# A change to a kernel

A Trainium2 kernel in raw Bass. Each change is traced through the code before it is run; then its result is given, and at the end why.

## The inputs

From the reference program:

~~~python
D_MODEL = 1024
BATCH = 1
SEQ = 512
DEPTH = 1
POOL_WINDOWS = (2, 4, 8, 16)
POOL_GROUPS = len(POOL_WINDOWS)
POOL_GROUP_W = 128
POOL_W = POOL_GROUPS * POOL_GROUP_W
N_HEADS = 8
HEAD_DIM = 64
N_KV_GROUPS = 2
HEADS_PER_GROUP = N_HEADS // N_KV_GROUPS
ATTN_W = N_HEADS * HEAD_DIM
KV_W = N_KV_GROUPS * HEAD_DIM
N_KV_SLOTS = 6
N_NSA_BRANCHES = 3
CMP_BLOCK = 32
CMP_STRIDE = 16
CMP_HIDDEN = 128
SEL_BLOCK = 64
N_SELECT = 16
WINDOW = 512
QUERY_CHUNK = 16
ROPE_THETA = 500000.0
ROT_DIM = HEAD_DIM // 4
N_MERGE = 2
D_FF = 2816
CONV_WIDTH = 3
IN_W = POOL_W + ATTN_W + N_KV_SLOTS * KV_W + N_HEADS * N_NSA_BRANCHES + N_MERGE * D_MODEL
RMS_EPS = 1e-6
NEG_INF = -1e30
SEL_FORCE = 1e9
DEPTH_2 = 2
MIX_WIDTH = D_MODEL
CONV_A_WIDTH = MIX_WIDTH // 4
DIFF_WIDTH = MIX_WIDTH // 2
CONF_WIDTH = MIX_WIDTH - CONV_A_WIDTH - DIFF_WIDTH
N_DIFF_HEADS = 4
DIFF_HEAD_DIM = DIFF_WIDTH // (2 * N_DIFF_HEADS)
DIFF_V_DIM = 2 * DIFF_HEAD_DIM
SHORT_CONV_K = 3
CONF_CONV_K = 31
def setup_inputs(seed=0):
    out = dict(first_inputs(seed))
    for name, value in second_inputs(seed + 1).items():
        if name != "x":
            out[name + "_2"] = value
    return out
def setup_inputs(seed=0):
    import zlib
    import numpy as np
    out = dict(_drawn_inputs(seed))
    spreads = {}
    factors = {'q_norm_g': 8.0,
     'k_norm_g': 8.0,
     'conv_b': 7.972,
     'glu_b_2': 8.0,
     'conf_dw_b_2': 4.279,
     'conf_ln_g_2': 21.213,
     'conf_ln_b_2': 22.175,
     'lam_k1_2': 5.535,
     'lam_k2_2': 8.0,
     'diff_subln_g_2': 5.237,
     'ffn_norm_g_2': 3.651,
     'final_norm_g_2': 7.992}
    for name, (base, spread) in spreads.items():
        noise = np.random.default_rng([zlib.crc32(name.encode()), seed]).standard_normal(out[name].shape)
        drawn = base * np.exp(spread * noise) if base else spread * noise
        out[name] = jnp.asarray(drawn.astype(out[name].dtype))
    for name, factor in factors.items():
        out[name] = (out[name] * factor).astype(out[name].dtype)
    return out
~~~

## The kernel

This version passes the check below. Parts that the changes do not touch are left out, as marked.

~~~python
from contextlib import ExitStack
import numpy as np
import concourse.bass as bass
from concourse import mybir
ALU = mybir.AluOpType
ACT = mybir.ActivationFunctionType
AX = mybir.AxisListType
F32 = mybir.dt.float32
F32R = mybir.dt.float32r
BF16 = mybir.dt.bfloat16
I32 = mybir.dt.int32
P = 128
S = 512
NT = S // P
D = 1024
KD = D // P
FF = 2816
KF = FF // P
CB = 8
DOWN_CHUNKS = -(-KF // CB)
N_CMP = (S - 32) // 16 + 1
LAYERS = 2
EPS = 1e-6
# ... lines 24 to 40 left out
C = {}
# ... lines 42 to 44 left out
    C[_name] = _at
    _at += _n
NC = _at
T_IN, N_IN = 15, 15
T_MIX, N_MIX = 3 * KD, 4 * KD
T_OUT = KD
T_UP = 2 * KF
# ... lines 52 to 55 left out
T_LAYER = T_LIN + T_OUT + T_UP + T_DOWN
N_LAYER = T_LIN + T_OUT + T_UP + KD
T_ALL = T_BLOCK1 + LAYERS * T_LAYER
assert T_LAYER % 2 == 0 and N_LAYER % 2 == 0
U_BLOCK1, U_LAYER = 9, 8
NU = 16
class Count:
    def __init__(self, const, terms=()):
        self.const, self.terms = const, tuple(terms)
    def __add__(self, n):
        return Count(self.const + n, self.terms)
    def loop(self, reg, step):
        return Count(self.const, self.terms + ((reg, step),))
    def half(self):
        assert all(s % 2 == 0 for _, s in self.terms)
        return Count(self.const // 2, [(r, s // 2) for r, s in self.terms])
    def even(self):
        assert all(s % 2 == 0 for _, s in self.terms)
        return self.const % 2
    def value(self, times=1):
        v = self.const * times
        for r, s in self.terms:
            v = r * (s * times) + v
        return v
    def low(self):
        return self.const
def wait(eng, sem, count, times=1):
    if count.low() > 0:
        eng.wait_ge(sem, count.value(times))
def build(nc, x, positions, positions2, weights, par1, par2, consts, masks, w1, w2, pool_w, out):
    ctx = ExitStack()
    with ctx:
# ... lines 88 to 96 left out
        def sem(name):
            return ctx.enter_context(nc.semaphore(name))
        xs = sb("xs", [P, KD, S])
# ... lines 100 to 102 left out
        wh = sb("wh", [P, 2, CB * P], F32R)
        wl = sb("wl", [P, 2, CB * P], F32R)
        cst = sb("cst", [P, NC])
        msk = sb("msk", [P, 2 * P + 256], BF16)
        pr1 = sb("pr1", [P, NP1])
        pr2 = sb("pr2", [P, LAYERS * NP2])
        par = sb("par", [P, NP2])
        cos = sb("cos", [P, S])
        sin = sb("sin", [P, S])
        cos2 = sb("cos2", [P, S])
        sin2 = sb("sin2", [P, S])
# ... lines 114 to 119 left out
        def big(name, unit, shape, dt=F32):
            size = int(np.prod(shape[1:])) * 4
            assert unit * UNIT + size <= 44 * UNIT, name
            return at(name, shape, dt, BIG + unit * UNIT)
# ... lines 124 to 129 left out
        pairs = sb("pairs", [P, S])
        assert top[0] <= nc.sbuf_usable_end, (top[0], nc.sbuf_usable_end)
        ident = cst[:, C["ident"]:C["ident"] + P]
        rot1 = cst[:, C["rot1"]:C["rot1"] + P]
# ... lines 134 to 136 left out
        halves = cst[:, C["halves"]:C["halves"] + 2]
# ... lines 138 to 140 left out
        def c1(name, i=0):
            return pr1[:, P1[name] + i:P1[name] + i + 1]
# ... lines 143 to 162 left out
        kcf = small2[:, 224:256]
        vcf = small2[:, 256:288]
        kct = small2[:, 288:320]
        csq = small2[:, 320:352]
        cyn = small2[:, 352:384]
        ctm = small2[:, 384:416]
        hid = small2[:, 416:480].rearrange("p (g n) -> p g n", g=2)
        kvraw = big("kvraw", 0, [P, 2, S])
        kk = big("kk", 2, [P, 2, S])
        vt = big("vt", 4, [P, 2, NT, P])
        qall = big("qall", 6, [P, 4, S])
        qcur = big("qcur", 10, [P, S])
        cmp_p = big("cmp_p", 11, [P, 8, 32])
# ... lines 176 to 183 stand in the diff
        pol = big("pol", 32, [P, 4, S], F32R)
        nh = big("nh", 36, [P, 4, S], F32R)
# ... lines 186 to 188 left out
        hh = big("hh", 0, [P, KF, S], F32R)
        hl = big("hl", KF, [P, KF, S], F32R)
# ... lines 191 to 199 left out
        lvc = big("lvc", 23, [P, NT, P])
        lp = big("lp", 24, [P, 2, 2, S])
        lpt = big("lpt", 28, [P, NT, S])
        lo_ = big("lo_", 32, [P, 4, S])
        ca = big("ca", 36, [P, 2, S])
        cg = big("cg", 38, [P, 2, S])
        yh = big("yh", 13, [P, KD, S], F32R)
        yl = big("yl", 21, [P, KD, S], F32R)
        posi = big("posi", 0, [P, S], I32)
        posf = big("posf", 1, [P, S])
# ... lines 210 to 229 stand in the diff
        tile_out = sem("tile_out")
        xh_ready = sem("xh_ready")
        xl_ready = sem("xl_ready")
        stat_ready = sem("stat_ready")
        root_ready = sem("root_ready")
        recip_ready = sem("recip_ready")
        bc_ready = sem("bc_ready")
        bc_read = sem("bc_read")
        sq_ready = sem("sq_ready")
        rot_in = sem("rot_in")
        rot_ready = sem("rot_ready")
        rot_read = sem("rot_read")
        tr_ready = sem("tr_ready")
        tr_read = sem("tr_read")
        sine_done = sem("sine_done")
# ... lines 245 to 254 left out
        R = ready
        block = ctx.enter_context(nc.Block())
        def cols(start, n):
            return slice(start, start + n) if isinstance(start, int) else bass.ds(start, n)
        def raw_slot(t):
            v = t.value()
            return raw[:, cols((v % 4) * (CB * P), CB * P)]
# ... lines 262 to 279 stand in the diff
                    sp.wait_ge(lo_ready, t - 3)
                sp.dma_start(raw[:, (t % 4) * CB * P:(t % 4 + 1) * CB * P], weights[source])\
# ... lines 282 to 295 stand in the diff
                    src = weights[bass.ds(chunk, 1), :, :].rearrange("o p c -> (o p) c")
# ... lines 297 to 303 stand in the diff
                sp.dma_start(out[m], ybuf[:, m % 2, :]).then_inc(stored[m % 2], 16)
            for i in range(2):
                sp.wait_ge(stored[i], 16 * (KD // 2))
        @block.gpsimd
        def _(pool):
            def rest(t):
                v = t.value()
                two = cols((v % 2) * (CB * P), CB * P)
# ... lines 312 to 315 left out
            with pool.Fori(0, T_ALL + 2) as t:
                rest(Count(0).loop(t, 1))
        @block.tensor
        def _(pe):
            mm = pe.matmul
            def tile(t, n, kh, kl, blocks=CB, blk0=0, first=True, last=True, count=True, feed=None, mid=None):
                s, b = t.even(), G[n.even()]
                if first:
# ... lines 324 to 339 stand in the diff
                if count:
                    i.then_inc(chunk_done, 1)
            def xk(t, n, feed=None, mid=None):
                tile(t, n, lambda k: xh[:, k, :], lambda k: xl[:, k, :], feed=feed, mid=mid)
            def stats(u, src, cols_, n=P, per=1, tiles=NT, start=lambda i: True):
                for i in range(tiles):
                    lists = src(i)
                    for a, s_ in enumerate(lists):
                        x_ = mm(STAT[0:n, per * i:per * (i + 1)], s_, cols_, start=a == 0, stop=a == len(lists) - 1)
                x_.then_inc(stat_ready, 1)
            def spread(u, src, n=P, tiles=NT, width=S):
                pe.wait_ge(recip_ready, (u + 1).value())
                wait(pe, bc_read, u)
# ... lines 353 to 363 stand in the diff
            pool_of = {11: 0, 12: 1, 13: 2, 14: 3}
            def head_stats(n):
                u = Count(norm_of[n])
                pe.wait_ge(sq_ready, norm_of[n])
                wait(pe, root_ready, u)
                stats(u, lambda i: [sq[:, 0, i * P:(i + 1) * P]], halves, per=2)
            def head_spread(n):
                spread(Count(norm_of[n]), lambda i: pairs[:, i * P:(i + 1) * P])
            def rotate(n):
                pe.wait_ge(rot_in, rot_of[n] + 1)
                if rot_of[n]:
                    pe.wait_ge(rot_read, rot_of[n])
                mm(ROT[:, :], rot1, tmp[:, rot_of[n] % 2, :], start=True, stop=True).then_inc(rot_ready, 1)
            def turn(n):
                pe.wait_ge(tile_out, n + 1)
                if tr_of[n]:
                    pe.wait_ge(tr_read, tr_of[n])
                for i in range(NT):
                    x_ = pe.transpose(TR[:, i * P:(i + 1) * P], ybuf[:, n % 2, i * P:(i + 1) * P], ident)
                x_.then_inc(tr_ready, 1)
            def pool_mix(g):
# ... lines 385 to 440 stand in the diff
            TB = [STAT, BC]
            pe.wait_ge(tile_out, N_IN)
            pe.wait_ge(R["pool_lo"], 4)
            with pe.Fori(0, 4) as j:
# ... lines 445 to 448 left out
                for g in range(2):
                    s = (TR, OUT)[g]
                    mm(s[:, 0:P], identb, cmp_mask[:, g * P:(g + 1) * P], start=True, stop=False)
                    for i in range(NT):
                        x_ = mm(s[:, i * 32:(i + 1) * 32], qcur[g * 64:(g + 1) * 64, i * P:(i + 1) * P],
# ... lines 454 to 501 left out
            tb, nb = Count(T_IN), Count(N_IN)
            with pe.Fori(0, KD // 2) as r:
                for m in range(2):
                    t, n = (tb + 3 * m).loop(r, 6), (nb + 4 * m).loop(r, 8)
                    xk(t, n)
                    xk(t + 1, n + 1)
                    tile(t + 2, n + 2, lambda k: poh[:, k, :], lambda k: pol[:, k, :], blocks=4, count=False)
                    tile(t + 2, n + 3, lambda k: nh[:, k, :], lambda k: nl[:, k, :], blocks=4, blk0=4)
            def out_and_ffn(tb, nb, ysrc, y_ready, u, feed):
                with pe.Fori(0, KD // 2) as r:
                    pe.wait_ge(y_ready[0], y_ready[1].value())
                    for m in range(2):
# ... lines 514 to 522 stand in the diff
                tb, nb = tb + T_UP, nb + T_UP
# ... lines 524 to 533 stand in the diff
            tb, nb = out_and_ffn(Count(T_IN + T_MIX), Count(N_IN + N_MIX), (mh, ml), (R["mix_lo"], Count(KD)),
                                 Count(8), Count(KD))
            down(tb, nb, Count(KF))
            with pe.Fori(0, LAYERS) as l:
                T = Count(T_BLOCK1).loop(l, T_LAYER)
                N = Count(N_BLOCK1).loop(l, N_LAYER)
                U0 = Count(U_BLOCK1).loop(l, U_LAYER)
                feed = Count(2 * KD).loop(l, 2 * KD)
                L1 = Count(1).loop(l, 1)
                def lam_sum():
                    pe.wait_ge(R["lam_in"], L1.value())
                    mm(POOLB[:, 0:2], ones, lamp, start=True, stop=True).then_inc(R["lam_psum"], 1)
                TRL = Count(3).loop(l, 4)
                def turn_v(i):
                    pe.wait_ge(tile_out, (N + (10 + i + 1)).value())
                    pe.wait_ge(tr_read, (TRL + i).value())
                    for c in range(NT):
                        x_ = pe.transpose(TR[:, c * P:(c + 1) * P], ybuf[:, (10 + i) % 2, c * P:(c + 1) * P], ident)
                    x_.then_inc(tr_ready, 1)
                RO = Count(7).loop(l, 8)
                def rotate_l(i):
                    pe.wait_ge(tile_out, (N + (14 + i + 1)).value())
# ... lines 556 to 570 stand in the diff
                    pe.wait_ge(tile_out, (N + T_LIN).value())
                    pe.wait_ge(rot_read, (RO + 8).value())
# ... lines 573 to 586 left out
                    def turn_l(i):
# ... lines 588 to 590 left out
                        for c in range(i + 1):
                            x_ = pe.transpose(TB[i % 2][:, c * P:(c + 1) * P], lp[:, i % 2, 0, c * P:(c + 1) * P], ident)
# ... lines 593 to 600 left out
                    for c in range(NT):
                        x_ = mm(OUT[:, c * P:S], lvc[:, c, :], lpt[:, c, c * P:S], start=c == 0, stop=c == 3)
# ... lines 603 to 608 left out
                spread(U0 + 1, lambda i: s_recip[:, i:i + 1].to_broadcast([P, P]))
                pe.wait_ge(R["ln_sq"], L1.value())
                ln_stats(U0 + 2, sq)
                spread(U0 + 2, lambda i: s_recip[:, i:i + 1].to_broadcast([P, P]))
                with pe.Fori(0, 4) as h:
                    u = (U0 + 3).loop(h, 1)
                    pe.wait_ge(sq_ready, Count(8).loop(l, 4).loop(h, 1).value())
                    stats(u, lambda i: [sq[:, 0, i * P:(i + 1) * P]], one)
                    spread(u, lambda i: s_recip[:, i:i + 1].to_broadcast([P, P]))
# ... lines 618 to 624 stand in the diff
                return act.activation(o, i, ACT.Copy, scale=scale)
            def head(t):
                s = t.even()
                act.wait_ge(raw_landed[s], (t.half() + 1).value(16))
                wait(act, chunk_done, t + -1)
                copy(wh[:, s, :], raw_slot(t)).then_inc(hi_ready, 1)
            def root(u, n, parts=P, scale=1.0, eps=EPS, plain=False):
                act.wait_ge(stat_ready, (u + 1).value())
                wait(act, recip_ready, u)
                o, i = s_root[0:parts, 0:n], STAT[0:parts, 0:n]
                if plain:
                    copy(o, i, scale=scale).then_inc(root_ready, 1)
                else:
                    act.activation(o, i, ACT.Sqrt, scale=scale, bias=eps_ap(eps)[0:parts, :]).then_inc(root_ready, 1)
# ... lines 639 to 642 left out
            def feed(m, k, g, n):
                if n is not None:
                    act.wait_ge(tile_out, (n + 1).value())
                wait(act, xl_ready, k + -1)
# ... lines 647 to 662 stand in the diff
                act.wait_ge(tile_out, n + 1)
                if 2 <= n < 8:
                    act.activation(sq[:, 0, :], ybuf[:, n % 2, :], ACT.Square).then_inc(sq_ready, 1)
                    root(Count(n - 1), 8, scale=1.0 / 64)
                if 8 <= n < 10:
                    act.wait_ge(tr_ready, n - 7)
                    copy(vt[:, n - 8, :, :].rearrange("p i d -> p (i d)"), TR[:, :]).then_inc(tr_read, 1)
                if n == 10:
# ... lines 671 to 696 stand in the diff
                U = Count(0).loop(j, NU)
# ... lines 698 to 740 left out
            def out_and_ffn(t, n, u, feed0, gain, h0, first_block):
                with act.Fori(0, KD // 2) as r:
                    for m in range(2):
                        tt = (t + m).loop(r, 2)
                        act.wait_ge(chunk_done, (tt + 1).value())
                        head(tt + 2)
                    for m in range(2):
# ... lines 748 to 755 stand in the diff
                with act.Fori(1, KF) as r:
                    for c in range(2):
                        act.wait_ge(chunk_done, (t + (c + 1)).loop(r, 2).value())
                        head((t + (c + 2)).loop(r, 2))
# ... lines 760 to 769 left out
            def down(t, n, feed0, gain):
                with act.Fori(0, KD // 2) as r:
                    for c in range(2 * DOWN_CHUNKS):
                        tt = (t + c).loop(r, 2 * DOWN_CHUNKS)
# ... lines 774 to 784 left out
            with act.Fori(0, LAYERS) as l:
                T = Count(T_BLOCK1).loop(l, T_LAYER)
                N = Count(N_BLOCK1).loop(l, N_LAYER)
                U0 = Count(U_BLOCK1).loop(l, U_LAYER)
                L1 = Count(1).loop(l, 1)
# ... lines 790 to 798 stand in the diff
                        act.wait_ge(tile_out, (N + (n + 1)).value())
                        act.activation(cg[:, n - 2, :], cg[:, n - 2, :], ACT.Sigmoid, bias=c2("glu_b", n))\
                            .then_inc(R["glu_sig"], 1)
                    if 10 <= n < 14:
                        act.wait_ge(tr_ready, Count(3 + n - 10 + 1).loop(l, 4).value())
                        copy(lv[:, :, (n - 10) * P:(n - 9) * P], TR[:, :].rearrange("p (c d) -> p c d", c=NT))\
                            .then_inc(tr_read, 1)
# ... lines 806 to 855 left out
        def _(dve):
# ... lines 857 to 873 left out
            def pair_recips(u, n, parts=P):
                dve.wait_ge(root_ready, (u + 1).value())
                dve.reciprocal(s_recip[0:parts, 0:n], s_root[0:parts, 0:n])
                dve.drain()
                dve.tensor_copy(pairs[0:parts, 0:64 * n].rearrange("p (u d) -> p u d", d=64),
                                s_recip[0:parts, 0:n].unsqueeze(2).to_broadcast([parts, n, 64])).then_inc(recip_ready, 1)
            def x_norm(u):
                recips(u, NT)
                dve.wait_ge(bc_ready, (u + 1).value())
                dve.tensor_copy(rstd[:, :], BC[:, :]).then_inc(bc_read, 1)
                dve.memset(sqacc[:, :], 0.0)
                dve.drain()
            def take(t, n, o, scale=None):
                dve.wait_ge(chunk_done, (t + 1).value())
                b = G[n.even()]
                if scale is None:
                    return tt(o, b[:, :], rstd[:, :], ALU.mult).then_inc(tile_out, 1)
                return mul3(o, b[:, :], scale, rstd[:, :]).then_inc(tile_out, 1)
            def tables(src, pf, an, tu, rd, inv, first):
                two_pi = 2.0 * np.pi
                c1_ = 6.28125
                c2_ = float(np.float32(np.round((two_pi - c1_) * 2 ** 18) / 2 ** 18))
# ... lines 896 to 906 stand in the diff
                    if c:
                        dve.wait_ge(sine_done, first + 1)
                    dve.drain()
                    fma(rd[:, :], tu[:, :], -c1_, an[:, :])
                    dve.drain()
                    fma(rd[:, :], tu[:, :], -c2_, rd[:, :])
                    dve.drain()
                    fma(rd[:, :], tu[:, :], -c3_, rd[:, :])
                    dve.drain()
# ... lines 916 to 921 stand in the diff
            dve.drain()
            dve.memset(small[:, 188:189], EPS)
# ... lines 924 to 940 stand in the diff
                mul3(tmp[:, i % 2, :], ybuf[:, n % 2, :], gain, BC[:, :]).then_inc(bc_read, 1)
                dve.drain()
                tt(tmp3[:, 0:S], tmp[:, i % 2, :], cos[:, :], ALU.mult).then_inc(rot_in, 1)
            def rotated(i, dst):
                dve.wait_ge(rot_ready, i + 1)
                tt(tmp2[:, 0:S], ROT[:, :], sin[:, :], ALU.mult).then_inc(rot_read, 1)
                dve.drain()
                tt(dst, tmp2[:, 0:S], tmp3[:, 0:S], ALU.add)
            dsts = [kk[:, 0, :], kk[:, 1, :]] + [qall[:, c, :] for c in range(4)]
            gains = [c1("sel_g"), c1("win_g")] + [q_g8] * 4
            def pooled(g):
# ... lines 952 to 967 left out
                tt(tmp[:, g % 2, 0:16], small2[:, 480:496], y[:, 0:16], ALU.subtract).then_inc(R["pool_in"], 1)
            def pool_rest(g):
                dve.wait_ge(R["pool_hi"], g + 1)
                stt(out=pol[:, g, :], in0=POOLB[:, :], scalar=c1("pool_scale", g), in1=poh[:, g, :].bitcast(F32),
                    op0=ALU.mult, op1=ALU.subtract).then_inc(R["pool_lo"], 1)
            def blocks(c, pe_name):
                for half in range(2):
# ... lines 975 to 982 stand in the diff
                take(Count(n), Count(n), kvraw[:, n, :] if n < 2 else ybuf[:, n % 2, :])
                if 2 <= n - 2 < 8:
# ... lines 985 to 1007 stand in the diff
            ends = lambda a: a[:, 16:S].rearrange("p (b l) -> p b l", l=16)[:, :, 15]
            tt(ctm[:, 0:31], cyn[:, 0:31], ends(cos), ALU.mult).then_inc(rot_in, 1)
            dve.wait_ge(rot_ready, 7)
# ... lines 1011 to 1016 stand in the diff
                U = Count(0).loop(j, NU)
# ... lines 1018 to 1020 left out
                sc = [b[:, 0:P].rearrange("p (u n) -> p u n", n=32) for b in (TR, OUT)]
# ... lines 1022 to 1026 left out
                for g in range(2):
                    x_ = tt(cmp_p[:, 4 * g:4 * g + 4, :], sc[g],
# ... lines 1029 to 1034 left out
                def scale(u):
# ... lines 1036 to 1274 left out
    def blocks(w):
        k, m = w.shape
        return w.reshape(k // P, P, m // P, P).transpose(2, 0, 1, 3)
# ... lines 1278 to 1307 left out
        ql, kl = (w[:, o:o + 512].reshape(D, 2, 4, 64).transpose(0, 2, 1, 3).reshape(D, 4, P) for o in (768, 1280))
        parts = [w[:, 2304:2816]]
# ... lines 1310 to 1319 left out
    par1 = np.zeros((P, NP1), np.float32)
# ... lines 1321 to 1333 left out
    par2 = np.zeros((P, LAYERS * NP2), np.float32)
# ... lines 1335 to 1351 left out
    consts = np.zeros((P, NC), np.float32)
    consts[:, C["ident"]:C["ident"] + P] = np.eye(P)
    for name, dim, half in (("rot1", 16, 8), ("rot2", 64, 32)):
# ... lines 1355 to 1362 left out
    inv1 = (500000.0 ** (-(np.arange(8) * 2.0 / 16))).astype(np.float32)
    consts[:, C["inv1"]] = np.where(p < 16, inv1[p % 8], 0.0)
    inv2 = np.float32(1) / (np.float32(10000) ** (np.arange(0, 64, 2, dtype=np.float32) / np.float32(64)))
# ... lines 1366 to 1368 left out
    masks = np.zeros((P, 2 * P + 256), np.float32)
# ... lines 1370 to 1376 left out
    masks = masks.astype(ml_dtypes.bfloat16)
    w1 = np.stack([np.concatenate([w.transpose(1, 0, 2)] * 2) for w in g["cmp_w1"][0]])
    w2 = np.stack([np.concatenate([w, w], 1) for w in g["cmp_w2"][0]], 1)
    pool_w = g["pool_w"][0].transpose(1, 0, 2)
# ... lines 1381 to 1393 left out
~~~

## The check

Each version is built for the chip and then run in the instruction-level simulator with its race detector on. The run must end, and the outputs must be finite and agree with the reference within bounds. A version can fail by a data race, a semaphore race, a deadlock, NaN or inf, wrong values, a read of memory that it has not written, or a refusal by the build. The simulator fills memory that was never written with NaN and refuses most reads of bytes that still belong to an earlier tile.

## Change 1, to the kernel above

~~~diff
--- before.py
+++ after.py
@@ -176,8 +176,8 @@
         cmp_pt = big("cmp_pt", 12, [32, 2, S])
         w2t = big("w2t", 14, [P, 2, P])
         poolw = big("poolw", 15, [P, 4, P])
-        w1t = big("w1t", 16, [P, 32, P])
-        blk = big("blk", 24, [P, 32, 31])
+        w1t = [big("w1k", 16, [P, 32, P]), big("w1v", 36, [P, 32, P])]
+        blk = [big("blk_k", 24, [P, 32, 31]), big("blk_v", 28, [P, 32, 31])]
         probs = big("probs", 16, [P, 4, S])
         pt = big("pt", 20, [P, 2, NT, S])
         poh = big("poh", 28, [P, 4, S], F32R)
@@ -210,20 +210,20 @@
         ang = big("ang", 2, [P, S])
         turns = big("turns", 3, [P, S])
         red = big("red", 4, [P, S])
-        posi2 = big("posi2", 8, [P, S], I32)
-        posf2 = big("posf2", 9, [P, S])
-        ang2 = big("ang2", 10, [P, S])
-        turns2 = big("turns2", 11, [P, S])
-        red2 = big("red2", 12, [P, S])
+        posi2 = big("posi2", 10, [P, S], I32)
+        posf2 = big("posf2", 11, [P, S])
+        ang2 = big("ang2", 12, [P, S])
+        turns2 = big("turns2", 13, [P, S])
+        red2 = big("red2", 32, [P, S])
         bank = [ctx.enter_context(nc.psum_tensor(f"bank{i}", [P, S], F32)) for i in range(8)]
         G = bank[0:2]
         ROT, POOLB, TR, STAT, BC, OUT = bank[2], bank[3], bank[4], bank[5], bank[6], bank[7]
         stored = [sem(f"stored{i}") for i in range(2)]
         raw_landed = [sem(f"raw_landed{i}") for i in range(2)]
-        x_landed = sem("x_landed")
+        x_landed = [sem(f"x_landed{i}") for i in range(2)]
+        gains_landed = sem("gains_landed")
         par_landed = sem("par_landed")
-        pos_landed = sem("pos_landed")
-        w1_landed = sem("w1_landed")
+        late_landed = sem("late_landed")
         hi_ready = sem("hi_ready")
         lo_ready = sem("lo_ready")
         chunk_done = sem("chunk_done")
@@ -262,18 +262,14 @@
         t0 = Count(0)
         @block.sync
         def _(sp):
-            sp.dma_start(cst[:, :], consts).then_inc(par_landed, 16)
-            sp.dma_start(pr1[:, :], par1).then_inc(par_landed, 16)
-            sp.dma_start(xs[:, :, :], x).then_inc(x_landed, 16)
+            sp.dma_start(pr1[:, :], par1).then_inc(gains_landed, 16)
+            for i in range(2):
+                half = slice(i * KD // 2, (i + 1) * KD // 2)
+                sp.dma_start(xs[:, half, :], x[:, half, :]).then_inc(x_landed[i], 16)
             for t in range(2):
                 sp.dma_start(raw[:, t * CB * P:(t + 1) * CB * P], weights[t]).then_inc(raw_landed[t], 16)
-            sp.dma_start(posi[:, :], positions.partition_broadcast(P)).then_inc(pos_landed, 16)
-            sp.dma_start(posi2[:, :], positions2.partition_broadcast(P)).then_inc(pos_landed, 16)
-            sp.dma_start(pr2[:, :], par2).then_inc(par_landed, 16)
-            sp.dma_start(msk[:, :], masks).then_inc(par_landed, 16)
-            sp.dma_start(w2t[:, :, :], w2).then_inc(par_landed, 16)
-            sp.dma_start(poolw[:, :, :], pool_w).then_inc(par_landed, 16)
-            sp.dma_start(w1t[:, :, :], w1[0]).then_inc(w1_landed, 16)
+            sp.dma_start(cst[:, :], consts).then_inc(par_landed, 16)
+            sp.dma_start(posi[:, :], positions.partition_broadcast(P)).then_inc(par_landed, 16)
             def load(t, source):
                 sp.wait_ge(raw_landed[t % 2], 16 * (t // 2))
                 if t >= 4:
@@ -282,14 +278,17 @@
                     .then_inc(raw_landed[t % 2], 16)
             load(2, 2)
             load(3, 3)
-            for t in range(4, 20):
-                load(t, t)
-            sp.wait_ge(R["hid_psum"], 1)
-            sp.dma_start(w1t[:, :, :], w1[1]).then_inc(w1_landed, 16)
-            trips = (T_ALL - 20) // 4
+            for c in range(2):
+                sp.dma_start(w1t[c][:, :, :], w1[c]).then_inc(late_landed, 16)
+            sp.dma_start(posi2[:, :], positions2.partition_broadcast(P)).then_inc(late_landed, 16)
+            sp.dma_start(pr2[:, :], par2).then_inc(late_landed, 16)
+            sp.dma_start(msk[:, :], masks).then_inc(late_landed, 16)
+            sp.dma_start(w2t[:, :, :], w2).then_inc(late_landed, 16)
+            sp.dma_start(poolw[:, :, :], pool_w).then_inc(late_landed, 16)
+            trips = (T_ALL - 4) // 4
             with sp.Fori(0, trips) as r:
                 for c in range(4):
-                    t = Count(20 + c).loop(r, 4)
+                    t = Count(4 + c).loop(r, 4)
                     chunk, landed, split = t.value(), t.half().value(16), (t + -3).value()
                     for v in (landed, split, chunk * (P * CB * P) * 4):
                         sp.compute_val(v)
@@ -297,7 +296,7 @@
                     sp.wait_ge(raw_landed[c % 2], landed)
                     sp.wait_ge(lo_ready, split)
                     sp.dma_start(raw[:, c * CB * P:(c + 1) * CB * P], src).then_inc(raw_landed[c % 2], 16)
-            for t in range(20 + 4 * trips, T_ALL + 2):
+            for t in range(4 + 4 * trips, T_ALL + 2):
                 load(t, t if t < T_ALL else t - T_ALL)
             for m in range(KD):
                 sp.wait_ge(R["out_ready"], m + 1)
@@ -324,16 +323,27 @@
                     wait(pe, tile_out, n + -1)
                 if blk0 == 0:
                     pe.wait_ge(hi_ready, (t + 1).value())
-                for k in range(blocks):
+                early = blocks - 1 if feed is not None else blocks
+                for k in range(early):
                     if feed is not None:
                         pe.wait_ge(xl_ready, (feed + (k + 1)).value())
                     w = wh[:, s, (blk0 + k) * P:(blk0 + k + 1) * P]
                     mm(b[:, :], w, kh(k), start=first and k == 0, stop=False)
                     mm(b[:, :], w, kl(k), start=False, stop=False)
-                if mid is not None:
+                if mid is not None and early == blocks:
                     mid()
                 if blk0 == 0:
                     pe.wait_ge(lo_ready, (t + 1).value())
+                if early < blocks:
+                    k = early
+                    for j in range(early):
+                        mm(b[:, :], wl[:, s, j * P:(j + 1) * P], kh(j), start=False, stop=False)
+                    pe.wait_ge(xl_ready, (feed + blocks).value())
+                    mm(b[:, :], wh[:, s, k * P:(k + 1) * P], kh(k), start=False, stop=False)
+                    mm(b[:, :], wh[:, s, k * P:(k + 1) * P], kl(k), start=False, stop=False)
+                    mm(b[:, :], wl[:, s, k * P:(k + 1) * P], kh(k), start=False, stop=True).then_inc(chunk_done, 1)
+                    mid()
+                    return
                 for k in range(blocks):
                     i = mm(b[:, :], wl[:, s, (blk0 + k) * P:(blk0 + k + 1) * P], kh(k),
                            start=False, stop=last and k == blocks - 1)
@@ -353,11 +363,12 @@
                 for i in range(tiles):
                     x_ = pe.transpose(BC[:, i * P:i * P + n], src(i), ident[0:n, 0:n])
                 x_.then_inc(bc_ready, 1)
-            def x_norm(u, feed):
+            def x_stats(u, feed):
                 pe.wait_ge(xl_ready, (feed + KD).value())
                 stats(u, lambda i: [sqacc[:, i * P:(i + 1) * P]], one)
+            def x_spread(u):
                 spread(u, lambda i: s_recip[:, i:i + 1].to_broadcast([P, P]))
-            pe.wait_ge(par_landed, 16 * 6)
+            pe.wait_ge(par_landed, 16 * 2)
             norm_of = {2: 1, 3: 2, 4: 3, 5: 4, 6: 5, 7: 6}
             rot_of = {n: i for i, n in enumerate((2, 3, 4, 5, 6, 7))}
             tr_of = {8: 0, 9: 1, 10: 2}
@@ -385,56 +396,62 @@
                 pe.wait_ge(R["pool_in"], g + 1)
                 if g:
                     pe.wait_ge(R["pool_lo"], g)
+                else:
+                    pe.wait_ge(R["hid_ready"], 2)
                 mm(POOLB[:, :], poolw[:, g, :], tmp[:, g % 2, :], start=True, stop=True).then_inc(R["pool_psum"], 1)
+            def compress(c):
+                pe.wait_ge(R["blk_ready"], c + 1)
+                if c:
+                    pe.wait_ge(R["hid_ready"], c)
+                for g in range(2):
+                    for l in range(32):
+                        x_ = mm((POOLB, OUT)[g][:, 0:31], w1t[c][g * 64:(g + 1) * 64, l, :],
+                                blk[c][g * 64:(g + 1) * 64, l, :], start=l == 0, stop=l == 31)
+                x_.then_inc(R["hid_psum"], 1)
+            def compress_out(c):
+                pe.wait_ge(R["hid_ready"], c + 1)
+                if c:
+                    pe.wait_ge(R["cmp_copied"], c)
+                mm(STAT[:, 0:62].rearrange("p (g n) -> p g n", g=2), w2t[:, c, :], hid[:, :, 0:31],
+                   start=True, stop=True).then_inc(R["cmp_psum"], 1)
             def after(n):
+                if n == 0:
+                    x_stats(Count(0), Count(0))
+                if n == 1:
+                    x_spread(Count(0))
                 if n - 1 in norm_of:
                     head_stats(n - 1)
                 if n - 2 in rot_of:
                     rotate(n - 2)
                 if n - 1 in tr_of:
                     turn(n - 1)
+                if n == 9:
+                    pe.wait_ge(late_landed, 16 * 7)
+                if n in (9, 10):
+                    compress(n - 9)
+                if n in (11, 12):
+                    compress_out(n - 11)
                 if n - 2 in pool_of:
                     pool_mix(pool_of[n - 2])
+                if n == 13:
+                    pe.wait_ge(sq_ready, 7)
+                    pe.wait_ge(R["cmp_copied"], 2)
+                    mm(STAT[0:32, 0:2], csq, halves, start=True, stop=True).then_inc(stat_ready, 1)
+                if n == 14:
+                    pe.wait_ge(recip_ready, 8)
+                    pe.wait_ge(bc_read, 7)
+                    pe.transpose(BC[:, 0:32], pairs[0:32, 0:P], ident[0:32, 0:32]).then_inc(bc_ready, 1)
+                    pe.wait_ge(tr_read, 3)
+                    pe.transpose(TR[0:32, 0:P], vcf, ident).then_inc(R["vct_psum"], 1)
             for n in range(N_IN):
                 xk(Count(n), Count(n), feed=Count(0) if n == 0 else None, mid=lambda: after(n))
-                if n == 0:
-                    x_norm(Count(0), Count(0))
                 if n - 1 in norm_of:
                     head_spread(n - 1)
+            pe.wait_ge(rot_in, 7)
+            pe.wait_ge(rot_read, 6)
+            mm(ROT[:, 0:32], rot1, cyn, start=True, stop=True).then_inc(rot_ready, 1)
             pool_mix(2)
-            def compress(c):
-                pe.wait_ge(w1_landed, 16 * (c + 1))
-                pe.wait_ge(R["blk_ready"], c + 1)
-                if c:
-                    pe.wait_ge(R["hid_ready"], c)
-                for g in range(2):
-                    for l in range(32):
-                        x_ = mm((ROT, BC)[g][:, 0:31], w1t[g * 64:(g + 1) * 64, l, :],
-                                blk[g * 64:(g + 1) * 64, l, :], start=l == 0, stop=l == 31)
-                x_.then_inc(R["hid_psum"], 1)
-            def compress_out(c):
-                pe.wait_ge(R["hid_ready"], c + 1)
-                if c:
-                    pe.wait_ge(R["cmp_copied"], c)
-                mm(TR[:, 0:62].rearrange("p (g n) -> p g n", g=2), w2t[:, c, :], hid[:, :, 0:31],
-                   start=True, stop=True).then_inc(R["cmp_psum"], 1)
-            pe.wait_ge(rot_read, 6)
-            pe.wait_ge(tr_read, 3)
-            pe.wait_ge(bc_read, 7)
-            compress(0)
             pool_mix(3)
-            compress_out(0)
-            compress(1)
-            compress_out(1)
-            pe.wait_ge(sq_ready, 7)
-            mm(STAT[0:32, 0:2], csq, halves, start=True, stop=True).then_inc(stat_ready, 1)
-            pe.wait_ge(recip_ready, 8)
-            pe.transpose(BC[:, 0:32], pairs[0:32, 0:P],
-                         ident[0:32, 0:32]).then_inc(bc_ready, 1)
-            pe.wait_ge(R["cmp_copied"], 2)
-            pe.transpose(TR[0:32, 0:P], vcf, ident).then_inc(R["vct_psum"], 1)
-            pe.wait_ge(rot_in, 7)
-            mm(ROT[:, 0:32], rot1, cyn, start=True, stop=True).then_inc(rot_ready, 1)
             pe.wait_ge(R["vct_ready"], 1)
             pe.wait_ge(rot_read, 7)
             SB = [G[0], G[1], ROT, POOLB]
@@ -514,9 +531,8 @@
                         tile((tb + m).loop(r, 2), (nb + m).loop(r, 2), lambda k: ysrc[0][:, k, :],
                              lambda k: ysrc[1][:, k, :])
                 tb, nb = tb + T_OUT, nb + KD
-                xk(tb, nb, feed=feed)
-                x_norm(u, feed)
-                xk(tb + 1, nb + 1)
+                xk(tb, nb, feed=feed, mid=lambda: x_stats(u, feed))
+                xk(tb + 1, nb + 1, mid=lambda: x_spread(u))
                 with pe.Fori(0, KF - 1) as r:
                     xk((tb + 2).loop(r, 2), (nb + 2).loop(r, 2))
                     xk((tb + 3).loop(r, 2), (nb + 3).loop(r, 2))
@@ -524,10 +540,11 @@
                 return tb, nb
             def down(tb, nb, h_lo):
                 with pe.Fori(0, KD // 2) as r:
-                    pe.wait_ge(R["h_lo"], h_lo.value())
                     for m in range(2):
                         for c in range(DOWN_CHUNKS):
                             k0 = CB * c
+                            if m == 0:
+                                pe.wait_ge(R["h_lo"], (h_lo + (min(k0 + CB, KF) - KF)).value())
                             tile((tb + (DOWN_CHUNKS * m + c)).loop(r, 2 * DOWN_CHUNKS), (nb + m).loop(r, 2),
                                  lambda k: hh[:, k0 + k, :], lambda k: hl[:, k0 + k, :],
                                  blocks=min(CB, KF - k0), first=c == 0, last=c == DOWN_CHUNKS - 1)
@@ -556,15 +573,17 @@
                     pe.wait_ge(rot_read, (RO + i).value())
                     mm(ROT[:, :], rot2, ybuf[:, (14 + i) % 2, :], start=True, stop=True).then_inc(rot_ready, 1)
                 def after_l(n):
+                    if n == 0:
+                        x_stats(U0, feed)
+                    if n == 1:
+                        x_spread(U0)
+                        lam_sum()
                     if 10 <= n - 1 < 14:
                         turn_v(n - 1 - 10)
                     if 14 <= n - 1 < 22:
                         rotate_l(n - 1 - 14)
                 for n in range(T_LIN):
                     xk(T + n, N + n, feed=feed if n == 0 else None, mid=lambda: after_l(n))
-                    if n == 0:
-                        x_norm(U0, feed)
-                        lam_sum()
                 rotate_l(7)
                 SL = [G[0], G[1], ROT, POOLB]
                 with pe.Fori(0, 4) as h:
@@ -618,7 +637,8 @@
                 tb, nb = out_and_ffn(T + T_LIN, N + T_LIN, (yh, yl), (R["y_lo"], Count(KD).loop(l, KD)), U0 + 7,
                                      Count(3 * KD).loop(l, 2 * KD))
                 down(tb, nb, Count(2 * KF).loop(l, KF))
-            x_norm(Count(U_BLOCK1 + LAYERS * U_LAYER), Count((2 + 2 * LAYERS) * KD))
+            x_stats(Count(U_BLOCK1 + LAYERS * U_LAYER), Count((2 + 2 * LAYERS) * KD))
+            x_spread(Count(U_BLOCK1 + LAYERS * U_LAYER))
         @block.scalar
         def _(act):
             def copy(o, i, scale=1.0):
@@ -647,16 +667,27 @@
                 copy(flat(xh)[:, cols(m * S, S)], flat(xs)[:, cols(m * S, S)], scale=g)
                 act.activation(sq[:, k.even(), :], flat(xs)[:, cols(m * S, S)], ACT.Square).then_inc(xh_ready, 1)
             act.wait_ge(R["zeroed"], 1)
-            act.wait_ge(par_landed, 16 * 6)
-            act.wait_ge(x_landed, 16)
-            head(Count(0))
-            head(Count(1))
+            act.wait_ge(gains_landed, 16)
             for m in range(KD):
+                if m % (KD // 2) == 0:
+                    act.wait_ge(x_landed[m // (KD // 2)], 16)
                 feed(m, Count(m), c1("mix_g", m), None)
-            for n, (o, i) in enumerate(((sin, red), (cos, red), (sin2, red2), (cos2, red2))):
-                act.wait_ge(R["tables"], n + 1)
-                act.activation(o[:, :], i[:, :], ACT.Sin).then_inc(sine_done, 1)
+                if m in (1, 3):
+                    head(Count(m // 2))
             root(Count(0), NT, scale=1.0 / D)
+            def sine(i):
+                o, a = ((sin, red), (cos, red), (sin2, red2), (cos2, red2))[i]
+                act.wait_ge(R["tables"], i + 1)
+                act.activation(o[:, :], a[:, :], ACT.Sin).then_inc(sine_done, 1)
+            def pool_head(g):
+                act.wait_ge(R["pool_psum"], g + 1)
+                copy(poh[:, g, :], POOLB[:, :], scale=c1("pool_scale", g)).then_inc(R["pool_hi"], 1)
+            def hidden_cmp(c):
+                act.wait_ge(R["hid_psum"], c + 1)
+                if c:
+                    act.wait_ge(R["cmp_psum"], c)
+                act.activation(hid[:, 0, 0:31], POOLB[:, 0:31], ACT.Silu)
+                act.activation(hid[:, 1, 0:31], OUT[:, 0:31], ACT.Silu).then_inc(R["hid_ready"], 1)
             for n in range(N_IN):
                 act.wait_ge(chunk_done, n + 1)
                 head(Count(n + 2))
@@ -671,26 +702,23 @@
                     act.wait_ge(tr_ready, 3)
                     act.activation(gates_t, TR[:, :].rearrange("p (i c) -> p i c", i=NT)[:, :, 0:24],
                                    ACT.Sigmoid).then_inc(tr_read, 1)
+                if n in (0, 1):
+                    sine(n)
+                if n in (9, 11):
+                    hidden_cmp((n - 9) // 2)
+                if n in (9, 10):
+                    sine(n - 7)
+                if n == 12:
+                    act.wait_ge(R["cmp_copied"], 1)
+                    act.activation(csq, kcf, ACT.Square).then_inc(sq_ready, 1)
+                if n == 13:
+                    root(Count(7), 2, parts=32, scale=1.0 / 64)
                 if n >= 13:
-                    g = n - 13
-                    act.wait_ge(R["pool_psum"], g + 1)
-                    copy(poh[:, g, :], POOLB[:, :], scale=c1("pool_scale", g)).then_inc(R["pool_hi"], 1)
-            act.wait_ge(R["pool_psum"], 3)
-            copy(poh[:, 2, :], POOLB[:, :], scale=c1("pool_scale", 2)).then_inc(R["pool_hi"], 1)
-            act.wait_ge(R["hid_psum"], 1)
-            act.activation(hid[:, 0, 0:31], ROT[:, 0:31], ACT.Silu)
-            act.activation(hid[:, 1, 0:31], BC[:, 0:31], ACT.Silu).then_inc(R["hid_ready"], 1)
-            act.wait_ge(R["pool_psum"], 4)
-            copy(poh[:, 3, :], POOLB[:, :], scale=c1("pool_scale", 3)).then_inc(R["pool_hi"], 1)
-            act.wait_ge(R["hid_psum"], 2)
-            act.wait_ge(R["cmp_psum"], 1)
-            act.activation(hid[:, 0, 0:31], ROT[:, 0:31], ACT.Silu)
-            act.activation(hid[:, 1, 0:31], BC[:, 0:31], ACT.Silu).then_inc(R["hid_ready"], 1)
-            act.wait_ge(R["cmp_copied"], 1)
-            act.activation(csq, kcf, ACT.Square).then_inc(sq_ready, 1)
-            root(Count(7), 2, parts=32, scale=1.0 / 64)
+                    pool_head(n - 13)
             act.wait_ge(R["vct_psum"], 1)
             copy(vct, TR[0:32, 0:P]).then_inc(R["vct_ready"], 1)
+            pool_head(2)
+            pool_head(3)
             TB = [STAT, BC]
             SB = [G[0], G[1], ROT, POOLB]
             with act.Fori(0, 4) as j:
@@ -748,8 +776,8 @@
                         feed(r * 2 + m, (feed0 + m).loop(r, 2), gain("ffn_g", r, m), (n + m).loop(r, 2))
                 t, n = t + T_OUT, n + KD
                 act.wait_ge(chunk_done, (t + 1).value())
+                root(u, NT, scale=1.0 / D)
                 head(t + 2)
-                root(u, NT, scale=1.0 / D)
                 act.wait_ge(chunk_done, (t + 2).value())
                 head(t + 3)
                 hidden(n, h0, 0, first_block)
@@ -790,9 +818,10 @@
                 act.wait_ge(R["par_ready"], L1.value())
                 for n in range(T_LIN):
                     act.wait_ge(chunk_done, (T + (n + 1)).value())
+                    if n == 0:
+                        root(U0, NT, scale=1.0 / D)
                     head(T + (n + 2))
                     if n == 0:
-                        root(U0, NT, scale=1.0 / D)
                         act.wait_ge(R["lam_psum"], L1.value())
                         act.activation(lame, POOLB[:, 0:2], ACT.Exp).then_inc(R["lam_exp"], 1)
                     if n in (2, 3):
@@ -896,11 +925,14 @@
                 c3_ = float(two_pi - c1_ - c2_)
                 magic = 1.5 * 2 ** 23
                 lim = 3.1415925
-                dve.tensor_copy(pf[:, :], src[:, :])
-                dve.drain()
-                ts(an[:, :], pf[:, :], inv, None, ALU.mult)
-                dve.drain()
                 for c in range(2):
+                    if c == 0:
+                        dve.tensor_copy(pf[:, :], src[:, :])
+                        dve.drain()
+                        ts(an[:, :], pf[:, :], inv, None, ALU.mult)
+                    else:
+                        yield
+                    dve.drain()
                     ts(tu[:, :], an[:, :], 1.0 / two_pi, 0.25 * c, ALU.mult, ALU.add)
                     dve.drain()
                     ts(tu[:, :], tu[:, :], magic, magic, ALU.add, ALU.subtract)
@@ -916,6 +948,7 @@
                     ts(rd[:, :], rd[:, :], float(np.pi / 2) * c, lim, ALU.add, ALU.min)
                     dve.drain()
                     ts(rd[:, :], rd[:, :], -lim, None, ALU.max).then_inc(R["tables"], 1)
+                yield
             dve.memset(small[:, :], 0.0)
             dve.memset(small2[:, :], 0.0)
             dve.memset(sqacc[:, :], 0.0)
@@ -924,17 +957,17 @@
             dve.memset(small[:, 189:190], LN_EPS)
             dve.drain()
             dve.memset(tmp2[:, :], 0.0).then_inc(R["zeroed"], 1)
-            dve.wait_ge(par_landed, 16 * 6)
-            dve.wait_ge(x_landed, 16)
+            dve.wait_ge(gains_landed, 16)
             for m in range(KD):
+                if m % (KD // 2) == 0:
+                    dve.wait_ge(x_landed[m // (KD // 2)], 16)
                 dve.drain()
                 feed(m, Count(m), c1("mix_g", m))
             ts(q_g8, c1("q_g"), 0.125, None, ALU.mult)
-            dve.wait_ge(pos_landed, 32)
-            tables(posi, posf, ang, turns, red, cst[:, C["inv1"]:C["inv1"] + 1], 0)
-            tables(posi2, posf2, ang2, turns2, red2, cst[:, C["inv2"]:C["inv2"] + 1], 2)
             x_norm(Count(0))
-            dve.wait_ge(sine_done, 4)
+            dve.wait_ge(par_landed, 32)
+            tables1 = tables(posi, posf, ang, turns, red, cst[:, C["inv1"]:C["inv1"] + 1], 0)
+            tables2 = tables(posi2, posf2, ang2, turns2, red2, cst[:, C["inv2"]:C["inv2"] + 1], 2)
             def normed(n, gain):
                 i = n - 2
                 dve.wait_ge(bc_ready, n)
@@ -975,8 +1008,14 @@
                     v = kvraw[:, c, 16 * half:16 * half + 16 * N_CMP].rearrange("p (b l) -> p l b", l=16)
                     e = pr1[:, P1[pe_name] + 16 * half:P1[pe_name] + 16 * half + 16].unsqueeze(2)\
                         .to_broadcast([P, 16, N_CMP])
-                    x_ = tt(blk[:, 16 * half:16 * half + 16, :], v, e, ALU.add)
+                    x_ = tt(blk[c][:, 16 * half:16 * half + 16, :], v, e, ALU.add)
                 x_.then_inc(R["blk_ready"], 1)
+            def copy_cmp(c):
+                dve.wait_ge(R["cmp_psum"], c + 1)
+                for g in range(2):
+                    x_ = dve.tensor_copy((kcf, vcf)[c][g * 64:(g + 1) * 64, 0:31],
+                                         STAT[g * 64:(g + 1) * 64, g * 31:g * 31 + 31])
+                x_.then_inc(R["cmp_copied"], 1)
             for n in range(N_IN):
                 if 2 <= n - 1 < 8:
                     pair_recips(Count(n - 2), 8)
@@ -985,23 +1024,25 @@
                     rotated(n - 4, dsts[n - 4])
                 if 2 <= n - 1 < 8:
                     normed(n - 1, gains[n - 3])
-                if n == 10:
+                if n < 2:
+                    next(tables1)
+                if n == 2:
+                    dve.drain()
                     blocks(0, "pe_k")
+                    blocks(1, "pe_v")
+                    dve.wait_ge(sine_done, 2)
+                if n in (9, 10):
+                    dve.wait_ge(late_landed, 16 * 7)
+                    next(tables2)
                 if n >= 11:
                     dve.drain()
                     pooled(n - 11)
+                if n in (11, 12):
+                    copy_cmp(n - 11)
                 if n >= 13:
                     pool_rest(n - 13)
-            pool_rest(2)
-            dve.wait_ge(R["hid_psum"], 1)
-            blocks(1, "pe_v")
-            pool_rest(3)
-            for c, dst in enumerate((kcf, vcf)):
-                dve.wait_ge(R["cmp_psum"], c + 1)
-                for g in range(2):
-                    x_ = dve.tensor_copy(dst[g * 64:(g + 1) * 64, 0:31], TR[g * 64:(g + 1) * 64, g * 31:g * 31 + 31])
-                x_.then_inc(R["cmp_copied"], 1)
-            pair_recips(Count(7), 2, parts=32)
+                if n == 13:
+                    pair_recips(Count(7), 2, parts=32)
             dve.wait_ge(bc_ready, 8)
             mul3(cyn[:, 0:32], kcf, c1("cmp_g"), BC[:, 0:32]).then_inc(bc_read, 1)
             dve.drain()
@@ -1011,6 +1052,9 @@
             tt(csq[:, 0:31], ROT[:, 0:31], ends(sin), ALU.mult)
             dve.drain()
             tt(kct[:, 0:31], csq[:, 0:31], ctm[:, 0:31], ALU.add).then_inc(rot_read, 1)
+            pool_rest(2)
+            pool_rest(3)
+            dve.wait_ge(sine_done, 4)
             dve.drain()
             SB = [G[0], G[1], ROT, POOLB]
             with dve.Fori(0, 4) as j:
~~~

### Trace

1. The hunks in order.
 - Views: `w1t` and `blk` become pairs (units 16 and 36, 24 and 28). `posi2`..`turns2` move to units 10-13 and `red2` to 32. `posi`, `posf`, `ang`, `turns`, `red` stay at 0-4.
 - Semaphores: `x_landed` is split in two. `gains_landed` and `late_landed` are new. `pos_landed` and `w1_landed` go.
 - SP queue: reordered; the weight loop starts at t = 4.
 - PE `tile`: with `feed`, the last block is finished after the low parts, then `mid()`.
 - PE: `x_norm` is split into `x_stats` and `x_spread`. Compression moves into `after(9..14)`, using POOLB, OUT and STAT.
 - PE `down`: `h_lo` is awaited per chunk.
 - ACT: sines, hidden layers and `root(Count(7))` move into the input loop.
 - DVE: `tables` becomes a generator stepped inside the input loop. `blocks`, `copy_cmp` and the pair reciprocals move in too.

2. Unit size. `kvraw` is `[P, 2, S]` fp32, 4096 bytes at unit 0, and `kk` starts at unit 2. `cos`-sized tiles are 2048 bytes and `w1t` (16 KiB) runs from 16 to `blk` at 24. A unit is therefore 2048 bytes.
 `w1v` fills 36-43 inside the 44-unit limit. `blk_v` takes 3968 bytes, units 28-29.

3. Does `blk_v` collide with `poh` (28-31)? The first `poh` write is `pool_head(0)`, which waits `pool_psum` 1. That comes from `pool_mix(0)`, whose new line is `pe.wait_ge(R["hid_ready"], 2)`. `hid_ready` 2 follows `hid_psum` 2, raised by the last matmul of `compress(1)`, the last reader of `blk_v`. Closed. `red2` at 32 is read by the sines at ACT n = 9 and 10, while `pol` is written after `pool_hi` 1 from ACT n = 13. Closed.

4. DMA semaphores. `par_landed` gets two DMAs and is awaited at 32. `late_landed` gets seven and is awaited at 112. Each half of `x` has its own semaphore. The Trainium skill's DMA page says only the full count means that all data landed, and every wait uses a full count. In the weight loop t = 4 has half 2, so landed is 32 and split is `lo_ready` >= 1; slot c = t % 4 holds because 4 is a multiple of 4.

5. Start-up order. ACT feeds eight blocks, with `head(0)` after m = 1 and `head(1)` after m = 3. PE tile 0 waits `xl_ready` 1..8, raises `chunk_done` to 1, then runs `x_stats`. ACT `root(0)` gets `stat_ready` 1. DVE `x_norm` then needs `bc_ready` 1, which `x_spread` raises in the middle of tile 1. Tile 1 needs `hi_ready` 2, already issued, and its tile wait `n + -1` is 0, so it is skipped. DVE passes `x_norm` and waits `par_landed` 32. No cycle.

6. The `tables` generator. Its body now contains `yield`, so `tables1 = tables(posi, posf, ...)` emits no instruction. The first emission is at the first `next(tables1)`, and that is `if n < 2: next(tables1)` inside the DVE input loop. Where in the body? The order is `pair_recips`, `take`, `rotated`, `normed`, and then `next`.
 Trip n = 0: `take(Count(0), Count(0), kvraw[:, 0, :])` multiplies bank G[0] by `rstd` and writes `kvraw[:, 0, :]`, bytes 0-2047 of unit 0. Then `next(tables1)` emits `dve.tensor_copy(pf[:, :], src[:, :])` with `src = posi`, also bytes 0-2047 of unit 0.
 The read comes after the overwrite. Does anything copy the positions out earlier? The only writer of `posi` is the DMA, and the only printed reader is this `tensor_copy`. The removed code ran both tables before `x_norm` and before any `take`, so this hazard is new.

7. Is the pair at least ordered? The DMA into `posi` is complete before the loop (`dve.wait_ge(par_landed, 32)`), so the DMA and `take(0)` do not race. Between `take(0)` and `tensor_copy(pf, src)` at n = 0 there is neither `drain` nor wait: the conditions for `rotated`, `normed` and `pair_recips` are false, and the c == 0 arm starts with the copy itself. Its first `dve.drain()` comes after the copy.
 The VectorE page says that consecutive DVE operations with no semaphore do not make a read after a write safe, and that the tail of a tile just written is seen stale. The kernel puts a drain before dependent DVE reads elsewhere, including the new `dve.drain()` ahead of `blocks` at n = 2. Hence a read after write on the same bytes that nothing orders.

8. If that pair were treated as ordered, the data would still be wrong. The copy converts fp32 bit patterns of the first projection as int32 positions. Most are integers of magnitude near 1e9, and the subtraction of multiples of two pi in fp32 cannot recover angles. The final `lim` clamp with min and max keeps the sine inputs in range, so `cos` and `sin` would be finite but wrong, and the rotated keys and queries with them.

9. The other units at these trips. `posf` (unit 1) is written and read at n = 0 before `take(1)` overwrites it. `ang` and `turns` (2, 3) live until n = 1; `kk` is first written by `rotated(0)` at n = 4. `red` (4) is read by `sine(1)`, and DVE waits `sine_done` 2 at n = 2; `vt` is written by ACT at n = 8, behind ACT's wait on a later `tile_out`. For `tables2`, units 10-13 and 32 have no other printed writer between the landing of `posi2` and n = 10. Only `posi` is hit.

10. Compression waits. ACT n = 9 waits `hid_psum` 1, raised in the middle of tile 9, before `chunk_done` 10. ACT n = 11 waits `hid_psum` 2 and `cmp_psum` 1, from tiles 10 and 11. DVE n = 11 waits `cmp_psum` 1 and n = 12 waits 2; tile 12 needs `cmp_copied` 1 from DVE n = 11.
 Tile 13 needs `sq_ready` 7 from ACT n = 12 and `cmp_copied` 2 from DVE n = 12. Tile 14 needs `recip_ready` 8 from DVE n = 13. Each is served by an earlier trip or in the middle of the tile of the same number, so no deadlock appears. STAT reuse at tile 11 follows ACT's last norm root at n = 7 through `hid_ready` 1.

11. Ranking. The fault certain on every schedule is in the first DVE trip: `take(0)` writes unit 0 and the next DVE instruction reads it as `posi`, undrained. A race detector meets the unordered pair long before any output is compared; wrong values are the second result if same-engine pairs are exempt. The wrappers in the left-out DVE lines are unseen, but no printed line puts a drain there. The forecast is a data race on the bytes shared by `kvraw[:, 0, :]` and `posi`, with finite wrong values as the alternative.

Verdict before the run: it fails with a data race (chance of passing: 5 in 100).

### Result

The version read memory that it had not written, or went out of bounds.

~~~text
RuntimeError: Attempt to read data for sbuf tensor posi_114 (id: 71) accessed memory that's potentially conflicting with
  - kvraw_74 (line 91, 
~~~

## Trying a fix

Step 6 found it: `posi_114` is the tile `posi` that `next(tables1)` reads, and `kvraw_74` is the tile `take(Count(0), ...)` wrote over it in unit 0. The message is cut after line 91. `posf` shares unit 1 with `kvraw`, so both move to units 6 and 7.

~~~diff
--- before.py
+++ after.py
@@ -206,6 +206,6 @@
         yh = big("yh", 13, [P, KD, S], F32R)
         yl = big("yl", 21, [P, KD, S], F32R)
-        posi = big("posi", 0, [P, S], I32)
-        posf = big("posf", 1, [P, S])
+        posi = big("posi", 6, [P, S], I32)
+        posf = big("posf", 7, [P, S])
         ang = big("ang", 2, [P, S])
         turns = big("turns", 3, [P, S])
~~~

Units 6 and 7 belong to `qall`, first written by `rotated(2, ...)` at n = 6, while `posi` and `posf` are last read at n = 0 on the same engine, with drains between. No space is added and no wait changes. The remaining risk is a second fault in the moved compression, pooling or sine work that this early stop hid, some of it resting on left-out lines. Chance of passing: 77 in 100.

The patched version passed the check.

The run confirms that moving `posi` and `posf` off `kvraw` removes the refusal, and that the moved compression, pooling and sine work passes the check; the patched version was not run on a chip. The patch cures the fault and gives up no overlap and no part of the change. Moving `posi` alone was not tested. `posf` was written and read at n = 0, before `take(1)`, so its move is a precaution.

## Why change 1 failed

The deciding rule comes from the check's statement: the simulator refuses most reads of bytes that belong to another tile by then. In the kernel before the change, both `tables` calls ran before `x_norm` and before any `take`, which protected the same overlap.

A chip would be harmed too: the copy would convert projection bits as int32 positions, with or without stale tail columns, and the angles would be wrong (not run).

The trace in hindsight. Step 6 found the cause, but step 11 gave it the wrong class: "A race detector meets the unordered pair long before any output is compared". That set the detector only against the output comparison. The check also says that the simulator "refuses most reads of bytes that still belong to an earlier tile", and that refusal does not depend on a drain. Step 6 had already established the two names and the order of write and read, so it could have been forecast before the run.

Step 7 rests on the VectorE page's same-engine hazard, which concerns a chip. The run does not show whether the detector flags such a pair. A drain would not have restored the positions anyway, as step 8 shows. In the patched version the pair of step 7 is gone, since `posi` no longer shares bytes with `kvraw`.

Step 2 checked only the size of `w1v`, not its overlap with `nh` at unit 36; the patched version keeps that placement and passes.

To carry over. When work is deferred into a loop by a generator, find its first `next` and check every overlaid input buffer against the writes that now come before it. If the overwriting write comes before the read and uses another tensor's name, the simulator's ownership refusal can come rather than a race report.
